# A change to a kernel

A Trainium2 kernel in Tile. Each change is traced through the code before it is run; then its result is given, and at the end why.

## The inputs

From the reference program:

~~~python
D_MODEL = 2048
BATCH = 1
SEQ = 512
DEPTH = 1
DEC_BATCH = 8
DEC_SEQ = 4
PAST_LEN = 2048
PAGE_SIZE = 128
HEAD_DIM = 64
D_CONV = D_MODEL // 2
N_HEADS = (D_MODEL // 2) // HEAD_DIM
D_ATTN = N_HEADS * HEAD_DIM
D_MIX = D_CONV + D_ATTN
CONV_A_WIDTH = 31
DIL_PATTERNS = ((128, 1), (512, 4), (2048, 16))
WIN_MAX = max(w for w, _ in DIL_PATTERNS)
ROPE_THETA = 10000.0
D_FF = 5632
FFN_CONV_WIDTH = 3
EPS = 1e-6
NEG_INF = -1e30
kernel_name = 'hymba_conformer_dilated_convffn_step'
_drawn_inputs = setup_inputs
def setup_inputs(seed: int = 0) -> dict:
    key = jax.random.key(seed)
    ks = jax.random.split(key, 26)
    def nrm(k, shape, s):
        return jax.random.normal(k, shape, jnp.float32) * s
    wb = min(WIN_MAX, PAST_LEN)
    L = DEPTH
    return {
        'x_prompt': nrm(ks[0], (BATCH, SEQ, D_MODEL), 1.0),
        'x_sample': nrm(ks[1], (DEC_BATCH, DEC_SEQ, D_MODEL), 1.0),
        'cache_win_k': nrm(ks[2], (L, DEC_BATCH, wb, N_HEADS, HEAD_DIM), 1.0),
        'cache_win_v': nrm(ks[3], (L, DEC_BATCH, wb, N_HEADS, HEAD_DIM), 1.0),
        'state_conv_a': nrm(ks[4], (L, DEC_BATCH, CONV_A_WIDTH - 1, D_CONV), 0.5),
        'state_ffn_conv': nrm(ks[5], (L, DEC_BATCH, FFN_CONV_WIDTH - 1, 2 * D_FF), 0.5),
        'c_prompt': nrm(ks[6], (BATCH, D_MODEL), 1.0),
        'c_sample': nrm(ks[7], (DEC_BATCH, D_MODEL), 1.0),
        'norm_mix_g': 1.0 + nrm(ks[8], (L, D_MODEL), 0.02),
        'norm_ffn_g': 1.0 + nrm(ks[9], (L, D_MODEL), 0.02),
        'w_ada': nrm(ks[10], (L, D_MODEL, 6 * D_MODEL), 0.5 * D_MODEL ** -0.5),
        'b_ada': nrm(ks[11], (L, 6 * D_MODEL), 0.02),
        'w_in': nrm(ks[12], (L, D_MODEL, 2 * D_CONV + 3 * D_ATTN), D_MODEL ** -0.5),
        'conv_a_w': nrm(ks[13], (L, CONV_A_WIDTH, D_CONV), CONV_A_WIDTH ** -0.5),
        'conv_a_b': nrm(ks[14], (L, D_CONV), 0.02),
        'ln_a_g': 1.0 + nrm(ks[15], (L, D_CONV), 0.02),
        'ln_a_b': nrm(ks[16], (L, D_CONV), 0.02),
        'q_norm_g': 1.0 + nrm(ks[17], (L, HEAD_DIM), 0.02),
        'k_norm_g': 1.0 + nrm(ks[18], (L, HEAD_DIM), 0.02),
        'w_out': nrm(ks[19], (L, D_MIX, D_MODEL), D_MIX ** -0.5),
        'w_up': nrm(ks[20], (L, D_MODEL, 2 * D_FF), D_MODEL ** -0.5),
        'ffn_conv_w': nrm(ks[21], (L, FFN_CONV_WIDTH, 2 * D_FF), FFN_CONV_WIDTH ** -0.5),
        'ffn_conv_b': nrm(ks[22], (L, 2 * D_FF), 0.02),
        'w_down': nrm(ks[23], (L, D_FF, D_MODEL), D_FF ** -0.5),
    }
def setup_inputs(seed=0):
    import zlib
    import numpy as np
    out = dict(_drawn_inputs(seed))
    spreads = {}
    factors = {'norm_mix_g': 2.77,
     'norm_ffn_g': 2.921,
     'conv_a_b': 8.0,
     'ln_a_g': 8.0,
     'ln_a_b': 8.0,
     'q_norm_g': 8.0,
     'k_norm_g': 2.839,
     'ffn_conv_b': 8.0}
    for name, (base, spread) in spreads.items():
        noise = np.random.default_rng([zlib.crc32(name.encode()), seed]).standard_normal(out[name].shape)
        drawn = base * np.exp(spread * noise) if base else spread * noise
        out[name] = __import__('jax').numpy.asarray(drawn.astype(out[name].dtype))
    for name, factor in factors.items():
        out[name] = (out[name] * factor).astype(out[name].dtype)
    return out
~~~

## The kernel

This version passes the check below.

~~~python
from collections import deque
from contextlib import ExitStack
from functools import partial
from itertools import chain
import numpy as np
import concourse.bass as bass
import concourse.tile as tile
from concourse import mybir
F32 = mybir.dt.float32
F32R = mybir.dt.float32r
AF = mybir.ActivationFunctionType
ALU = mybir.AluOpType
AX = mybir.AxisListType
PSUM = bass.MemoryType.PSUM
P = 128
D = 2048
KT = D // P
SEQ = 512
DB = 8
DT = 4
HALF = 272
HP = 256
HS = 16
N_HEADS = 16
HD = 64
NP = N_HEADS // 2
DC = 1024
CT = DC // P
W_CONV = 31
D_FF = 5632
FT = D_FF // P
UT = 2 * FT
PAST = 2048
EPS = 1e-6
NEG = -1e30
PATTERNS = ((128, 1), (512, 4), (2048, 16))
NOLD = 896
NKEY = NOLD + DB * DT
USEG = 2 + SEQ
UW = USEG + DB * (2 + DT)
UN = UW - 2
CHUNK = 4
NCHUNK = FT // CHUNK
RAW_W = 3
RAW_S = 4
W_BUFS = 5
T_BUFS = 4
RATE = 1.85
TAPS = 4
SIDE2 = 4
SIDE3 = 1.4
ADA_STAGES = ([(q, 4 + q) for q in range(4)] + [(8, 9), (10, 11)] +
              [(12 + q, 16 + q) for q in range(4)] + [(20, 21), (22, 23)])
D2D = (PAST - DT) * DC // 8
OFF_IDENT, OFF_ONES, OFF_BLK = 0, 128, 256
OFF_HMASK = 384
C_SMALL = 392
C_ROPE = 2 * 2 * HALF
C_PM = 4 * P
C_SM = NKEY
def sample_positions():
    pos = np.arange(PAST)
    keep = (pos >= PAST - 512) | (pos % 16 < DT)
    return pos[keep]
def log_mult(delta):
    m = np.zeros(delta.shape, np.int64)
    for window, dil in PATTERNS:
        m += (delta >= 0) & (delta <= window) & (delta % dil == 0)
    return np.where(m > 0, 8.0 * np.log(np.maximum(m, 1)), NEG).astype(np.float32)
def token_positions():
    s = np.tile(PAST + np.arange(DT), DB // 2)
    return np.concatenate([np.arange(256), s, np.arange(256, 512), s])
def constants():
    small = np.zeros((P, C_SMALL), np.float32)
    small[:, OFF_IDENT:OFF_IDENT + P] = np.eye(P)
    small[:, OFF_ONES:OFF_ONES + P] = 1.0
    small[:, OFF_BLK:OFF_BLK + P] = np.kron(np.eye(2), np.ones((HD, HD)))
    rows = np.arange(P)
    small[:, OFF_HMASK:OFF_HMASK + 8] = ((rows // DT) % 8)[:, None] == np.arange(8)[None, :]
    half = HD // 2
    inv = np.float32(10000.0) ** (-np.arange(half, dtype=np.float32) / np.float32(half))
    ang = inv.astype(np.float32)[:, None] * token_positions().astype(np.float32)[None, :]
    cos, sin = np.cos(ang).astype(np.float32), np.sin(ang).astype(np.float32)
    rope = np.concatenate([np.tile(cos, (4, 1)), np.tile(np.concatenate([-sin, sin]), (2, 1))], axis=1)
    q = np.arange(P)
    pm = np.concatenate([log_mult(128 * (3 - b) + q[:, None] - q[None, :]) for b in range(4)], axis=1)
    t = rows % DT
    old = log_mult(PAST + t[:, None] - sample_positions()[None, :])
    b = rows // 16
    kb, kt = np.arange(DB * DT) // DT, np.arange(DB * DT) % DT
    new = np.where(b[:, None] == kb[None, :], log_mult(t[:, None] - kt[None, :]), np.float32(NEG))
    sm = np.concatenate([old, new], axis=1)
    return small, rope.astype(np.float32), pm.astype(np.float32), sm.astype(np.float32)
def build(ctx, tc, A):
    nc = tc.nc
    def pool(name, bufs=1, space=None, side=None, to=ctx):
        kw = {"name": name, "bufs": bufs}
        if space is not None:
            kw["space"] = space
        if side is not None:
            kw["side"] = side
        return to.enter_context(tc.tile_pool(**kw))
    pers = pool("pers")
    wp = pool("wp")
    hlp = pool("hlp")
    halfp = pool("halfp", bufs=2)
    ps_main = pool("ps_main", bufs=2, space=PSUM)
    def f32(p, shape, name, **kw):
        return p.tile(shape, F32, name=name, **kw)
    def main_ps():
        return ps_main.tile([P, 2, 512], F32, name="acc")
    def halves(t):
        return t[:, :, 0:HALF]
    def pv(t):
        return t[:, :, 0:HP]
    def sv(t):
        return t[:, :, HP:HALF]
    def sv4(t):
        return t[:, :, HP:HALF].rearrange("p c (b t) -> p c b t", t=DT)
    def strided(view, dims):
        return bass.AP(view.tensor, view.offset, [list(view.ap[0])] + dims)
    def per_batch(ap):
        return ap.rearrange("p (c b o) -> p c b o", c=2, o=1).broadcast_to([P, 2, DB // 2, DT])
    small = f32(pers, [P, C_SMALL], "small")
    nc.scalar.dma_start(small, A["c_small"])
    ident = small[:, OFF_IDENT:OFF_IDENT + P]
    ones = small[:, OFF_ONES:OFF_ONES + P]
    blk = small[:, OFF_BLK:OFF_BLK + P]
    hmask = small[:, OFF_HMASK:OFF_HMASK + 8]
    cin = f32(pers, [P, KT, 9], "cin")
    nc.scalar.dma_start(cin, A["cT"])
    params = f32(pers, [P, 96 + 2 * KT + 2], "params")
    nc.scalar.dma_start(params, A["params"])
    b_ada = params[:, 0:96]
    g_mix = params[:, 96:96 + KT]
    g_ffn = params[:, 96 + KT:96 + 2 * KT]
    cw = f32(pers, [P, CT, W_CONV + 3], "cw")
    nc.scalar.dma_start(cw, A["conv_a"])
    qkg = f32(pers, [P, 4], "qkg")
    nc.scalar.dma_start(qkg, A["qk_g"])
    eps_t = f32(pers, [P, 1], "eps_t")
    nc.vector.memset(eps_t, EPS)
    modT = f32(pers, [P, 96, 9], "modT")
    SH1, SC1, G1, SH2, SC2, G2 = (16 * i for i in range(6))
    silc = cin
    silu_ins = nc.scalar.activation(silc, cin, AF.Silu).ins
    def raw_tile():
        return wp.tile([P, 1024], F32, name="raw_s", bufs=RAW_S)
    def load_w(src):
        raw = wp.tile([P, 1024], F32, name="raw_w", bufs=RAW_W)
        ins = nc.sync.dma_start(raw, src).ins
        return raw.rearrange("p (u a m) -> p u a m", u=2, m=P), ins
    def split_w(r3):
        hi = wp.tile([P, 4, P], F32R, name="whi", bufs=3)
        lo = wp.tile([P, 4, P], F32R, name="wlo", bufs=3)
        split(hi, lo, r3)
        return hi, lo
    def mm3(out, whi, wlo, xhi, xlo, start, stop):
        prods = ((whi, xhi), (whi, xlo), (wlo, xhi))
        for i, (w, x) in enumerate(prods):
            for c in range(2):
                nc.tensor.matmul(out[:, c, 0:HALF], lhsT=w, rhs=x[:, c, :],
                                 start=start and i == 0, stop=stop and i == 2)
    def mm_unit(out, src, xhi, xlo, k0, start, stop):
        raw, ins = load_w(src)
        for u in range(2):
            hi, lo = split_w(raw[:, u])
            for a in range(4):
                k = 4 * u + a
                mm3(out, hi[:, a, :], lo[:, a, :], xhi[:, k0 + k], xlo[:, k0 + k],
                    start and k == 0, stop and k == 7)
        return ins
    def mm_pair_unit(outs, src, xhi, xlo, k0, start, stop):
        raw, _ = load_w(src)
        for u in range(2):
            hi, lo = split_w(raw[:, u])
            for a in range(4):
                k = 2 * u + a // 2
                mm3(outs[a % 2], hi[:, a, :], lo[:, a, :], xhi[:, k0 + k], xlo[:, k0 + k],
                    start and k == 0, stop and k == 3)
    def run(*gens):
        for g in gens:
            for _ in g:
                pass
    background = deque()
    pend = [iter(())]
    def tick(n):
        for _ in range(min(n, len(background))):
            background.popleft()()
    def interleave(main, side, rate, bg):
        due = 0.0
        for n, _ in enumerate(main):
            tick(bg)
            if n % 2:
                next(pend[0], None)
            due += rate
            while due >= 1.0:
                due -= 1.0
                next(side, None)
    def ada_stage(psp, tmp, s):
        ps = psp.tile([P, 512], F32, name="x", bufs=1)
        for kt in range(KT):
            t = raw_tile()
            nc.sync.dma_start(t, A["w_ada"][s, kt])
            for j in range(4):
                nc.tensor.matmul(ps[32 * j:32 * j + 9, 0:256], lhsT=silc[:, kt, :],
                                 rhs=t[:, 256 * j:256 * j + 256], start=kt == 0, stop=kt == KT - 1)
            yield
        st = tmp.tile([P, 256], F32, name="ast", bufs=1)
        nc.gpsimd.memset(st, 0.0)
        for j in range(4):
            nc.scalar.copy(st[32 * j:32 * j + 9, 0:256], ps[32 * j:32 * j + 9, 0:256])
        pt = psp.tile([P, 512], F32, name="m")
        for q in range(2):
            nc.tensor.transpose(pt[:, q * P:(q + 1) * P], st[:, q * P:(q + 1) * P], ident)
        pt_v = pt[:, 0:256].rearrange("p (s j x) -> p j s x", s=2, x=32)
        for u in range(2):
            t0 = 4 * ADA_STAGES[s][u]
            nc.vector.tensor_tensor(
                modT[:, t0:t0 + 4, :].rearrange("p (j s) r -> p j s r", j=2),
                pt_v[:, 2 * u:2 * u + 2, :, 0:9],
                b_ada[:, t0:t0 + 4].rearrange("p (j s o) -> p j s o", j=2, o=1).broadcast_to([P, 2, 2, 9]),
                op=ALU.add)
    def scale_fold(base, gains, k0, n):
        m = modT[:, base + k0:base + k0 + n, :]
        nc.vector.scalar_tensor_tensor(
            m, m, 1.0, gains[:, k0:k0 + n].rearrange("p (k o) -> p k o", o=1).broadcast_to([P, n, 9]),
            op0=ALU.add, op1=ALU.mult)
    def wtile(tmp):
        return tmp.tile([P, 2, HALF], F32, name="w", bufs=W_BUFS)
    def newton(dst, r, v, tmp, add, mul):
        a = wtile(tmp)
        nc.vector.scalar_tensor_tensor(a, v, add, r, op0=ALU.add, op1=ALU.mult)
        nc.vector.scalar_tensor_tensor(a, a, mul, r, op0=ALU.mult, op1=ALU.mult)
        nc.vector.scalar_tensor_tensor(dst, a, 1.5, r, op0=ALU.add, op1=ALU.mult)
    def rstd_from(ps, n, tmp, dst):
        r = wtile(tmp)
        nc.scalar.activation(r, halves(ps), AF.Ln, bias=eps_t[:, 0:1], scale=1.0 / n)
        nc.scalar.activation(r, r, AF.Exp, scale=-0.5)
        newton(dst, r, halves(ps), tmp, n * EPS, -0.5 / n)
    def sumsq(acc, src, tmp, first):
        if first:
            nc.scalar.activation(acc, src, AF.Square)
        else:
            sq = wtile(tmp)
            nc.scalar.activation(sq, src, AF.Square)
            nc.vector.tensor_tensor(acc, acc, sq, op=ALU.add)
    def ones_sum(ps, w, src, start=True, stop=True):
        for c in range(2):
            nc.tensor.matmul(ps[:, c, 0:HALF], lhsT=w, rhs=src[:, c, :], start=start, stop=stop)
    def modulated(xk, rstd, sc, sh, hi, lo, tmp):
        xn = wtile(tmp)
        nc.vector.tensor_tensor(xn, xk, rstd, op=ALU.mult)
        nc.scalar.activation(pv(xn), pv(xn), AF.Identity, bias=modT[:, sh, 0:1], scale=modT[:, sc, 0:1])
        nc.vector.tensor_tensor(sv4(xn), sv4(xn), per_batch(modT[:, sc, 1:9]), op=ALU.mult)
        nc.vector.tensor_tensor(sv4(xn), sv4(xn), per_batch(modT[:, sh, 1:9]), op=ALU.add)
        nc.scalar.copy(hi, xn)
        nc.vector.tensor_tensor(lo, xn, hi.bitcast(F32), op=ALU.subtract)
    def gated_add(dst, ps, gate, tmp):
        nc.vector.scalar_tensor_tensor(pv(dst), pv(ps), modT[:, gate, 0:1], pv(dst),
                                       op0=ALU.mult, op1=ALU.add)
        t = tmp.tile([P, 2, HS], F32, name="tg")
        nc.vector.tensor_tensor(t.rearrange("p c (b t) -> p c b t", t=DT), sv4(ps),
                                per_batch(modT[:, gate, 1:9]), op=ALU.mult)
        nc.vector.tensor_tensor(sv(dst), sv(dst), t, op=ALU.add)
    def split(hi, lo, src):
        nc.scalar.copy(hi, src)
        nc.vector.tensor_tensor(lo, src, hi.bitcast(F32), op=ALU.subtract)
    def hl_tiles():
        return (hlp.tile([P, KT, 2, HALF], F32R, name="hhi"), hlp.tile([P, KT, 2, HALF], F32R, name="hlo"))
    def half_tile():
        return halfp.tile([P, 8, 2, HALF], F32, name="half")
    mid = ctx.enter_context(ExitStack())
    psm = pool("psm", bufs=3, space=PSUM, to=mid)
    with tc.issue_after(silu_ins):
        nc.scalar.preload_act_table_set("natural_log_exp_and_others")
    b1 = mid.enter_context(ExitStack())
    wk = pool("wk", bufs=4, to=b1)
    w_in = A["w_in"]
    rope = f32(wk, [P, 2, 2, HALF], "rope", bufs=1)
    pm = f32(wk, [P, C_PM], "pm", bufs=1)
    mixO = mixA = None
    qs = f32(pers, [P, NP, 2, HS], "qs")
    kn = f32(pers, [P, NP, 2, HS], "kn")
    vn = f32(pers, [P, NP, 2, HS], "vn")
    r1 = mid.enter_context(ExitStack())
    part = f32(pool("partp", to=r1, side="right"), [P, 6, 2, HALF], "part")
    def qkr_tile():
        return wk.tile([P, 2, HALF], F32, name="qkr", bufs=4)
    xh = [half_tile(), half_tile()]
    for i in range(4):
        nc.sync.dma_start(xh[i // 2][:, 4 * (i % 2):4 * (i % 2) + 4], A["xT"][:, 4 * i:4 * i + 4])
    ssum = qkr_tile()
    for k in range(KT):
        sumsq(ssum, xh[k // 8][:, k % 8], wk, k == 0)
    rstd1 = qkr_tile()
    ps = main_ps()
    ones_sum(ps, ones, ssum)
    rstd_from(ps, D, wk, rstd1)
    hhi, hlo = hl_tiles()
    nc.scalar.dma_start(rope, A["c_rope"])
    nc.scalar.dma_start(pm, A["c_pm"])
    for s in range(4):
        run(ada_stage(psm, wk, s))
        scale_fold(SC1, g_mix, 4 * s, 4)
        for k in range(4 * s, 4 * s + 4):
            modulated(xh[k // 8][:, k % 8], rstd1, SC1 + k, SH1 + k, hhi[:, k], hlo[:, k], wk)
        for i in range(3):
            pss = [main_ps(), main_ps()]
            mm_pair_unit(pss, A["w_in0"][i, s], hhi, hlo, 4 * s, True, True)
            for j in range(2):
                dst = part[:, 2 * i + j]
                if s == 0:
                    nc.scalar.copy(dst, halves(pss[j]))
                else:
                    nc.vector.tensor_tensor(dst, halves(pss[j]), dst, op=ALU.add)
    mixO = half_tile()
    def qk_tile(src, n, dst_new, hp):
        sq = wtile(wk)
        nc.scalar.activation(sq, src, AF.Square)
        qg = wtile(wk)
        for s in range(4):
            a, b = 32 * s, 32 * (s ^ 1)
            nc.scalar.copy(qg[a:a + 32], src[b:b + 32])
        r = wtile(wk)
        ss = []
        for c in range(2):
            s_ps = psm.tile([P, 512], F32, name="m")
            nc.tensor.matmul(s_ps[:, 0:HALF], lhsT=blk, rhs=sq[:, c, :], start=True, stop=True)
            nc.scalar.activation(r[:, c], s_ps[:, 0:HALF], AF.Ln, bias=eps_t[:, 0:1], scale=1.0 / HD)
            ss.append(s_ps)
        nc.scalar.activation(r, r, AF.Exp, scale=-0.5)
        for c in range(2):
            nc.vector.scalar_tensor_tensor(sq[:, c], ss[c][:, 0:HALF], HD * EPS, r[:, c], op0=ALU.add, op1=ALU.mult)
        out = qkr_tile()
        nc.vector.scalar_tensor_tensor(out, src, qkg[:, n:n + 1], rope[:, 0], op0=ALU.mult, op1=ALU.mult)
        nc.vector.scalar_tensor_tensor(qg, qg, qkg[:, 2 + n:3 + n], rope[:, 1], op0=ALU.mult, op1=ALU.mult)
        nc.vector.scalar_tensor_tensor(sq, sq, -0.5 / HD, r, op0=ALU.mult, op1=ALU.mult)
        nc.vector.scalar_tensor_tensor(r, sq, 1.5, r, op0=ALU.add, op1=ALU.mult)
        nc.vector.tensor_tensor(out, out, qg, op=ALU.add)
        nc.vector.tensor_tensor(out, out, r, op=ALU.mult)
        nc.gpsimd.tensor_copy(dst_new[:, hp], sv(out))
        return out
    def attn_prompt(hp, qr, kr, vt):
        for qi in range(4):
            n = P * (qi + 1)
            pts = []
            for par in range(2):
                rows = slice(HD * par, HD * par + HD)
                s_ps = psm.tile([P, 512], F32, name="m")
                lq = qr[rows, qi // 2, P * (qi % 2):P * (qi % 2) + P]
                if qi == 3:
                    nc.tensor.matmul(s_ps, lhsT=lq, rhs=kr[rows, :, 0:HP], start=True, stop=True)
                else:
                    n0 = min(n, HP)
                    nc.tensor.matmul(s_ps[:, 0:n0], lhsT=lq, rhs=kr[rows, 0, 0:n0], start=True, stop=True)
                    if qi == 2:
                        nc.tensor.matmul(s_ps[:, HP:n], lhsT=lq, rhs=kr[rows, 1, 0:P], start=True, stop=True)
                p = wk.tile([P, 512], F32, name="t2k", bufs=T_BUFS)
                st = wk.tile([P, 3], F32, name="st", bufs=8)
                nc.vector.tensor_tensor_reduce(p[:, 0:n], s_ps[:, 0:n], pm[:, 512 - n:512], scale=1.0,
                                               scalar=-3.0e38, op0=ALU.add, op1=ALU.max, accum_out=st[:, 0:1])
                nc.vector.tensor_scalar(st[:, 1:2], st[:, 0:1], -0.125, None, op0=ALU.mult)
                nc.scalar.activation(p[:, 0:n], p[:, 0:n], AF.Exp, bias=st[:, 1:2], scale=0.125, accum_out=st[:, 2:3])
                nc.vector.reciprocal(st[:, 0:1], st[:, 2:3])
                nc.vector.tensor_scalar(p[:, 0:n], p[:, 0:n], st[:, 0:1], None, op0=ALU.mult)
                t_ps = psm.tile([P, 512], F32, name="m")
                for kj in range(qi + 1):
                    nc.tensor.transpose(t_ps[:, P * kj:P * kj + P], p[:, P * kj:P * kj + P], ident)
                pt = wk.tile([P, 512], F32, name="t2k", bufs=T_BUFS)
                nc.scalar.copy(pt[:, 0:n], t_ps[:, 0:n])
                pts.append(pt)
            o_ps = psm.tile([P, 512], F32, name="m")
            for kj in range(qi + 1):
                for par in range(2):
                    rows = slice(HD * par, HD * par + HD)
                    nc.tensor.matmul(o_ps[rows, 0:P], lhsT=vt[:, kj, rows],
                                     rhs=pts[par][:, P * kj:P * kj + P], start=kj == 0, stop=kj == qi,
                                     skip_group_check=True)
            nc.scalar.copy(mixO[:, hp, qi // 2, P * (qi % 2):P * (qi % 2) + P], o_ps[:, 0:P])
            yield
    def project(t):
        if t < 6:
            return part[:, t]
        ps = main_ps()
        mm_unit(ps, w_in[t, 0], hhi, hlo, 0, True, False)
        yield
        mm_unit(ps, w_in[t, 1], hhi, hlo, 8, False, True)
        src = wtile(wk)
        nc.scalar.copy(src, halves(ps))
        yield
        return src
    def qkv(hp):
        src = yield from project(3 * hp)
        qr = qk_tile(src, 0, qs, hp)
        src = yield from project(3 * hp + 1)
        kr = qk_tile(src, 1, kn, hp)
        nc.scalar.dma_start(A["o_k_p"][hp], pv(kr))
        vT = yield from project(3 * hp + 2)
        nc.scalar.dma_start(A["o_v_p"][hp], pv(vT))
        nc.gpsimd.tensor_copy(vn[:, hp], sv(vT))
        run(pend[0])
        vt = wk.tile([P, 4, P], F32, name="vt", bufs=1)
        t_ps = psm.tile([P, 512], F32, name="m")
        for kj in range(4):
            nc.tensor.transpose(t_ps[:, P * kj:P * kj + P],
                                vT[:, kj // 2, P * (kj % 2):P * (kj % 2) + P], ident)
        nc.scalar.copy(vt.rearrange("p a b -> p (a b)"), t_ps)
        pend[0] = attn_prompt(hp, qr, kr, vt)
        yield
    def finish_attention():
        yield from pend[0]
    def ada_rest(stages, psp, tmp):
        for s in stages:
            yield from ada_stage(psp, tmp, s)
    def gate_tile(ps_g):
        sig = wtile(wk)
        sig_ins = nc.scalar.activation(sig, halves(ps_g), AF.Sigmoid).ins
        with tc.issue_after(sig_ins):
            nc.scalar.preload_act_table_set("natural_log_exp_and_others")
        return sig
    def conv_tile(i, ps_v, sig):
        g_p = r2p.tile([P, 30 + SEQ], F32, name="g_p", bufs=2)
        g_s = r2p.tile([P, DB, 30 + DT], F32, name="g_s", bufs=2)
        nc.gpsimd.memset(g_p[:, 0:30], 0.0)
        nc.scalar.dma_start(g_s, A["state_a"][i])
        nc.vector.tensor_tensor(g_p[:, 30:].rearrange("p (c n) -> p c n", c=2), pv(ps_v), pv(sig), op=ALU.mult)
        nc.vector.tensor_tensor(g_s.rearrange("p (c b) w -> p c b w", c=2)[:, :, :, 30:],
                                sv4(ps_v), sv4(sig), op=ALU.mult)
        acc = mixA[:, i]
        pa = pv(acc)
        def win(j):
            return g_p[:, j:j + SEQ].rearrange("p (c n) -> p c n", c=2)
        def tap(j):
            nc.vector.scalar_tensor_tensor(pa, win(j), cw[:, i, j:j + 1], pa, op0=ALU.mult, op1=ALU.add)
        def sample(c):
            pr = wk.tile([P, 4, DT, W_CONV + 1], F32, name="t2k", bufs=T_BUFS)
            win_s = strided(g_s[:, 4 * c:4 * c + 4, :], [[30 + DT, 4], [1, DT], [1, W_CONV]])
            taps = cw[:, i, 0:W_CONV].rearrange("p (a o j) -> p a o j", a=1, o=1).broadcast_to([P, 4, DT, W_CONV])
            nc.vector.tensor_tensor(pr[:, :, :, 0:W_CONV], win_s, taps, op=ALU.mult)
            nc.vector.tensor_reduce(sv4(acc)[:, c], pr[:, :, :, 0:W_CONV], axis=AX.X, op=ALU.add)
            if c:
                nc.vector.tensor_scalar(sv(acc), sv(acc), cw[:, i, W_CONV:W_CONV + 1], None, op0=ALU.add)
                nc.scalar.dma_start(A["o_ca_s"][i], g_s)
        nc.scalar.activation(pa, win(0), AF.Identity, bias=cw[:, i, W_CONV:W_CONV + 1], scale=cw[:, i, 0:1])
        nc.scalar.dma_start(A["o_ca_p"][i], g_p[:, SEQ:])
        background.extend(partial(sample, c) for c in range(2))
        background.extend(partial(tap, j) for j in range(1, W_CONV))
    def conv_group(i):
        sig = None
        for t in (1, 0):
            ps = main_ps()
            for h in range(2):
                mm_unit(ps, w_in[24 + 2 * i + t, h], hhi, hlo, 8 * h, h == 0, h == 1)
                if h and t:
                    sig = gate_tile(ps)
                elif h:
                    conv_tile(i, ps, sig)
                yield
    hk = NOLD // 2
    def attn_sample(j):
        vnew = r2p.tile([DB * DT, 2, 256], F32, name="vnew")
        t_ps = psm.tile([P, 512], F32, name="m")
        for n in range(2):
            nc.tensor.transpose(t_ps[0:32, P * n:P * n + P], vn[:, 2 * j + n].rearrange("p c n -> p (c n)"), ident)
        for n in range(2):
            nc.scalar.copy(vnew[:, n], t_ps[0:32, 0:256])
        qb = r2p.tile([P, DB, 2, 32], F32, name="qb")
        nc.gpsimd.memset(qb, 0.0)
        for n in range(2):
            for par in range(2):
                rows = slice(HD * par, HD * par + HD)
                for o in range(2):
                    col = 16 * o + (2 * n + par) * DT
                    nc.gpsimd.tensor_copy(qb.rearrange("p (b o) n x -> p b o n x", o=2)[rows, :, o, n, col:col + DT],
                                          qs[rows, 2 * j + n].rearrange("p c (b o t) -> p (c b) o t", o=2, t=DT)[:, :, o])
        p = r2p.tile([P, NKEY], F32, name="p")
        st = wk.tile([P, 6], F32, name="sst", bufs=2)
        for h in range(2):
            w = hk + 32 * h
            s_ps = psm.tile([P, 512], F32, name="x", bufs=1)
            for o in range(2):
                for n in range(2):
                    ks = []
                    for u in range(2):
                        t = raw_tile()
                        nc.sync.dma_start(t[:, 0:2 * hk], A["kT_c"][j, h, o, n, u])
                        ks += [t[:, 0:hk], t[:, hk:2 * hk]]
                    for g in range(4):
                        nc.tensor.matmul(s_ps[32 * g:32 * g + 32, 0:hk], lhsT=qb[:, 2 * g + o, n, :],
                                         rhs=ks[g], start=o == 0 and n == 0, stop=o == 1 and n == 1,
                                         skip_group_check=True)
                    if h:
                        for g in range(4):
                            nc.tensor.matmul(s_ps[32 * g:32 * g + 32, hk:w], lhsT=qb[:, 2 * g + o, n, :],
                                             rhs=kn[:, 2 * j + n].rearrange("p c n -> p (c n)"),
                                             start=False, stop=o == 1 and n == 1, skip_group_check=True)
                yield
            nc.vector.tensor_tensor_reduce(p[:, h * hk:h * hk + w], s_ps[:, 0:w], smk[:, h * hk:h * hk + w], scale=1.0,
                                           scalar=st[:, 0:1] if h else -3.0e38, op0=ALU.add, op1=ALU.max,
                                           accum_out=st[:, 2 * h:2 * h + 1])
        nc.vector.tensor_scalar(st[:, 3:4], st[:, 2:3], -0.125, None, op0=ALU.mult)
        nc.scalar.activation(p, p, AF.Exp, bias=st[:, 3:4], scale=0.125, accum_out=st[:, 4:5])
        nc.vector.reciprocal(st[:, 5:6], st[:, 4:5])
        nc.vector.tensor_scalar(p, p, st[:, 5:6], None, op0=ALU.mult)
        yield
        o_ps = psm.tile([P, 512], F32, name="x", bufs=1)
        for kt in range(8):
            w = P if kt < 7 else 32
            if kt % 4 == 0:
                t_ps = psm.tile([P, 512], F32, name="m")
                for q in range(4):
                    wq = P if kt + q < 7 else 32
                    nc.tensor.transpose(t_ps[0:wq, P * q:P * q + P], p[:, P * (kt + q):P * (kt + q) + wq], ident)
                pT = wk.tile([P, 512], F32, name="t2k", bufs=T_BUFS)
                if kt == 0:
                    nc.scalar.copy(pT, t_ps)
                else:
                    nc.scalar.copy(pT[:, 0:384], t_ps[:, 0:384])
                    nc.scalar.copy(pT[0:32, 384:512], t_ps[0:32, 384:512])
            rhs = []
            for u in range(2):
                if kt < 7:
                    t = raw_tile()
                    nc.sync.dma_start(t, A["v_c"][j, kt, u])
                    rhs += [t[:, 0:512], t[:, 512:1024]]
                else:
                    rhs += [vnew.rearrange("p a b -> p (a b)")] * 2
            for g in range(4):
                c0 = P * (kt % 4) + 32 * g
                nc.tensor.matmul(o_ps[32 * g:32 * g + 32, :], lhsT=pT[0:w, c0:c0 + 32], rhs=rhs[g],
                                 start=kt == 0, stop=kt == 7)
            yield
        om = wk.tile([P, 8, HD], F32, name="t2k", bufs=T_BUFS)
        nc.vector.tensor_tensor(om, o_ps.rearrange("p (h d) -> p h d", d=HD),
                                hmask.rearrange("p (h o) -> p h o", o=1).broadcast_to([P, 8, HD]), op=ALU.mult)
        od = wk.tile([P, HD], F32, name="t2k", bufs=T_BUFS)
        nc.vector.tensor_reduce(od, om.rearrange("p h d -> p d h"), axis=AX.X, op=ALU.add)
        t_ps = psm.tile([P, 512], F32, name="m")
        nc.tensor.transpose(t_ps[0:HD, 0:P], od, ident)
        src = t_ps[0:HD, 0:P].rearrange("p (c b n r t) -> p c b n r t", c=2, n=2, r=2, t=DT)
        for n in range(2):
            for par in range(2):
                nc.scalar.copy(sv4(mixO[HD * par:HD * par + HD, 2 * j + n]), src[:, :, :, n, par, :])
        yield
    run(qkv(0), qkv(1))
    r1.close()
    mixA = half_tile()
    r2 = mid.enter_context(ExitStack())
    r2p = pool("r2", to=r2, side="right")
    smk = f32(r2p, [P, C_SM], "smk")
    nc.scalar.dma_start(smk, A["c_sm"])
    side = chain(ada_rest(range(4, 6), psm, wk), attn_sample(0), ada_rest(range(6, 8), psm, wk), attn_sample(1),
                 ada_rest(range(8, 10), psm, wk), attn_sample(2))
    seq = [("a", 0), ("h", 2), ("a", 1), ("h", 3), ("a", 2), ("h", 4), ("a", 3), ("h", 5), ("a", 4), ("h", 6),
           ("a", 5), ("a", 6), ("a", 7), ("h", 7)]
    interleave(chain.from_iterable(conv_group(i) if k == "a" else qkv(i) for k, i in seq), side, RATE, TAPS)
    run(side)
    tick(len(background))
    ps = main_ps()
    for i in range(CT):
        ones_sum(ps, ones, mixA[:, i], start=i == 0, stop=i == CT - 1)
    mean = wtile(wk)
    nc.scalar.activation(mean, halves(ps), AF.Copy, scale=-1.0 / DC)
    ps = main_ps()
    for i in range(CT):
        nc.vector.tensor_tensor(mixA[:, i], mixA[:, i], mean, op=ALU.add)
        sq = wtile(wk)
        nc.scalar.activation(sq, mixA[:, i], AF.Square)
        ones_sum(ps, ones, sq, start=i == 0, stop=i == CT - 1)
    rstd = wtile(wk)
    rstd_from(ps, DC, wk, rstd)
    mhi, mlo = hl_tiles()
    for i in range(CT):
        nc.vector.tensor_tensor(mixA[:, i], mixA[:, i], rstd, op=ALU.mult)
        silu_ins = nc.scalar.activation(mixA[:, i], mixA[:, i], AF.Silu, bias=cw[:, i, W_CONV + 2:W_CONV + 3],
                                        scale=cw[:, i, W_CONV + 1:W_CONV + 2]).ins
        split(mhi[:, i], mlo[:, i], mixA[:, i])
    with tc.issue_after(silu_ins):
        nc.scalar.preload_act_table_set("natural_log_exp_and_others")
    x2 = [half_tile()]
    nc.scalar.dma_start(x2[0], A["xT"][:, 0:8])
    def gated(m, ps, tmp):
        gated_add(x2[m // 8][:, m % 8], ps, G1 + m, tmp)
    def first_pair(h, tmp):
        pss = [main_ps(), main_ps()]
        for q in range(2):
            mm_pair_unit(pss, A["w_out0"][2 * h + q], mhi, mlo, 8 * h + 4 * q, q == 0, q == 1)
            yield
        for j in range(2):
            gated(j, pss[j], tmp)
    def conv_half():
        yield from first_pair(0, wk)
        for m in range(2, 8):
            ps = main_ps()
            mm_unit(ps, A["w_out"][m, 0], mhi, mlo, 0, True, True)
            gated(m, ps, wk)
            yield
    side = chain(finish_attention(), attn_sample(3))
    interleave(conv_half(), side, SIDE2, 0)
    run(side)
    scale_fold(SC2, g_ffn, 0, KT)
    nc.scalar.dma_start(A["o_k_n"], kn)
    nc.scalar.dma_start(A["o_v_n"], vn)
    for i in range(CT):
        split(mhi[:, 8 + i], mlo[:, 8 + i], mixO[:, i])
    r2.close()
    b1.close()
    o1 = mid.enter_context(ExitStack())
    op = pool("op", bufs=4, to=o1)
    x2.append(half_tile())
    nc.scalar.dma_start(x2[1], A["xT"][:, 8:16])
    ssum2 = op.tile([P, 2, HALF], F32, name="ssum", bufs=1)
    def rest():
        yield from first_pair(1, op)
        for m in range(2):
            sumsq(ssum2, x2[0][:, m], op, m == 0)
        for m in range(2, KT):
            ps = main_ps()
            for h in range(1 if m < 8 else 0, 2):
                mm_unit(ps, A["w_out"][m, h], mhi, mlo, 8 * h, h == 0 or m < 8, h == 1)
                yield
            gated(m, ps, op)
            sumsq(ssum2, x2[m // 8][:, m % 8], op, False)
    side = ada_rest(range(10, 12), psm, op)
    interleave(rest(), side, SIDE3, 0)
    run(side)
    rstd2 = op.tile([P, 2, HALF], F32, name="rstd", bufs=1)
    ps = main_ps()
    ones_sum(ps, ones, ssum2)
    rstd_from(ps, D, op, rstd2)
    h2hi, h2lo = hl_tiles()
    for k in range(KT):
        modulated(x2[k // 8][:, k % 8], rstd2, SC2 + k, SH2 + k, h2hi[:, k], h2lo[:, k], op)
    mid.close()
    fs = ctx.enter_context(ExitStack())
    psf = pool("psf", bufs=2, space=PSUM, to=fs)
    fp = pool("fp", bufs=1, to=fs)
    fw = f32(fp, [P, UT, 4], "fw")
    nc.scalar.dma_start(fw, A["ffn_conv"])
    copies = [(n, b, i) for n in "kv" for b in range(DB) for i in range(8)]
    turn = [0]
    def ffn_ps():
        turn[0] += 1
        if turn[0] % 2:
            return main_ps()
        return psf.tile([P, 2, 512], F32, name="acc2")
    def shift_cache(ins, n=1):
        for _ in range(n):
            if copies:
                name, b, i = copies.pop(0)
                with tc.issue_after(ins):
                    nc.sync.dma_start(
                        A[f"o_{name}_s"][b, i * D2D:(i + 1) * D2D].rearrange("(p f) -> p f", p=P),
                        A[f"cache_{name}"][b, DT * DC + i * D2D:DT * DC + (i + 1) * D2D].rearrange("(p f) -> p f", p=P))
    def up_conv(m, st_in, tails, slot, ps=None):
        if ps is None:
            ps = ffn_ps()
            for h in range(2):
                ins = mm_unit(ps, A["w_up"][m, h], h2hi, h2lo, 8 * h, h == 0, h == 1)
                if h:
                    shift_cache(ins)
        us = fp.tile([P, UW], F32, name="us", bufs=2)
        seg = us[:, USEG:].rearrange("p (b w) -> p b w", w=2 + DT)
        nc.gpsimd.memset(us[:, 0:2], 0.0)
        nc.gpsimd.tensor_copy(seg[:, :, 0:2], st_in[:, slot])
        nc.scalar.copy(us[:, 2:USEG].rearrange("p (c n) -> p c n", c=2), pv(ps))
        nc.scalar.copy(us[:, USEG:].rearrange("p (c b w) -> p c b w", c=2, w=2 + DT)[:, :, :, 2:], sv4(ps))
        nc.gpsimd.tensor_copy(tails[:, slot, 0, :], us[:, SEQ:SEQ + 2])
        nc.gpsimd.tensor_copy(tails[:, slot, 1:9, :], seg[:, :, DT:DT + 2])
        acc = fp.tile([P, UN], F32, name="ca", bufs=2)
        nc.scalar.activation(acc, us[:, 0:UN], AF.Identity, bias=fw[:, m, 3:4], scale=fw[:, m, 0:1])
        for j in (1, 2):
            nc.vector.scalar_tensor_tensor(acc, us[:, j:j + UN], fw[:, m, j:j + 1], acc, op0=ALU.mult, op1=ALU.add)
        return acc
    acts = {}
    def up_pair(f, st_in, tails, j):
        pss = (None, None)
        if f == 0:
            pss = (ffn_ps(), ffn_ps())
            for q in range(4):
                mm_pair_unit(pss, A["w_up0"][q], h2hi, h2lo, 4 * q, q == 0, q == 3)
        gt = up_conv(f, st_in, tails, 2 * j, pss[0])
        vl = up_conv(FT + f, st_in, tails, 2 * j + 1, pss[1])
        nc.scalar.activation(gt, gt, AF.Silu)
        a = fp.tile([P, 2, HALF], F32, name="a", bufs=1)
        nc.vector.tensor_tensor(pv(a), gt[:, 0:SEQ].rearrange("p (c n) -> p c n", c=2),
                                vl[:, 0:SEQ].rearrange("p (c n) -> p c n", c=2), op=ALU.mult)
        def smp(t):
            return strided(t[:, USEG:UN], [[24, 2], [6, 4], [1, DT]])
        nc.vector.tensor_tensor(sv4(a), smp(gt), smp(vl), op=ALU.mult)
        hi = fp.tile([P, 2, HALF], F32R, name="ahi", bufs=6)
        lo = fp.tile([P, 2, HALF], F32R, name="alo", bufs=6)
        split(hi, lo, a)
        acts[f] = (hi, lo)
    def down(c, last):
        for mp in range(8):
            raw, ins = load_w(A["w_down"][c, mp])
            if mp % 2:
                shift_cache(ins)
            for j in range(2):
                m = 2 * mp + j
                hi, lo = split_w(raw[:, j])
                ps = ffn_ps()
                for k in range(CHUNK):
                    ahi, alo = acts[CHUNK * c + k]
                    mm3(ps, hi[:, k, :], lo[:, k, :], ahi, alo, k == 0, k == CHUNK - 1)
                xm = x2[m // 8][:, m % 8]
                gated_add(xm, ps, G2 + m, fp)
                if last:
                    nc.scalar.dma_start(A["o_y"][m], xm)
    for c in range(NCHUNK):
        st_in = fp.tile([P, 2 * CHUNK, DB, 2], F32, name="st_in", bufs=2)
        nc.scalar.dma_start(st_in, A["state_f"][c])
        tails = fp.tile([P, 2 * CHUNK, 9, 2], F32, name="tails", bufs=2)
        for j in range(CHUNK):
            up_pair(CHUNK * c + j, st_in, tails, j)
            if c and j == 1:
                down(c - 1, False)
        nc.scalar.dma_start(A["o_fc"][c], tails)
    down(NCHUNK - 1, True)
    assert not copies
def tok(xp, xs):
    s = xs.reshape(DB * DT, -1)
    return np.concatenate([xp[0:256], s[0:16], xp[256:512], s[16:32]], axis=0)
def untok(y):
    p = np.concatenate([y[0:256], y[272:528]], axis=0)
    s = np.concatenate([y[256:272], y[528:544]], axis=0)
    return p, s
def chan(a, n):
    return np.asarray(a).reshape(n, P).T
def kernel(**inputs):
    import concourse.bacc as _bacc
    from concourse.bass_utils import run_bass_kernel_spmd as _run
    I = {k: np.asarray(v) for k, v in inputs.items()}
    small, rope, pm, sm = constants()
    def units(w, tiles):
        a = w.reshape(2, 8, P, -1, P)
        a = a.transpose(3, 0, 2, 1, 4)
        return np.ascontiguousarray(a[tiles].reshape(len(tiles), 2, P, 8 * P))
    xT = np.ascontiguousarray(tok(I["x_prompt"][0], I["x_sample"]).T.reshape(KT, P, 2, HALF).transpose(1, 0, 2, 3))
    c9 = np.concatenate([I["c_prompt"], I["c_sample"]], axis=0)
    cT = np.ascontiguousarray(c9.T.reshape(KT, P, 9).transpose(1, 0, 2))
    params = np.concatenate([chan(I["b_ada"][0], 96), chan(I["norm_mix_g"][0], KT), chan(I["norm_ffn_g"][0], KT),
                             np.zeros((P, 2), np.float32)], axis=1)
    conv_a = np.concatenate([I["conv_a_w"][0], I["conv_a_b"], I["ln_a_g"], I["ln_a_b"]], axis=0)
    conv_a = np.ascontiguousarray(conv_a.T.reshape(CT, P, W_CONV + 3).transpose(1, 0, 2))
    ffn_conv = np.concatenate([I["ffn_conv_w"][0], I["ffn_conv_b"]], axis=0)
    ffn_conv = np.ascontiguousarray(ffn_conv.T.reshape(UT, P, 4).transpose(1, 0, 2))
    qk_g = np.stack([np.tile(np.roll(g, s), 2) for s in (0, HD // 2) for g in (I["q_norm_g"][0], I["k_norm_g"][0])],
                    axis=1)
    def pair_units(w, pairs):
        a = w.reshape(4, 4, P, -1, P)[:, :, :, pairs]
        return np.ascontiguousarray(a.transpose(3, 0, 2, 1, 4, 5).reshape(len(pairs), 4, P, 8 * P))
    a_tiles = [t for i in range(CT) for t in (i, CT + i)]
    qkv_tiles = [16 + 8 * n + hp for hp in range(NP) for n in range(3)]
    w_in = units(I["w_in"][0], np.array(qkv_tiles + a_tiles))
    w_in0 = pair_units(I["w_in"][0], np.array(qkv_tiles[:6]).reshape(3, 2))
    w_out0 = pair_units(I["w_out"][0], np.array([[0, 1]]))[0]
    w_up0 = pair_units(I["w_up"][0], np.array([[0, FT]]))[0]
    w_ada = I["w_ada"][0].reshape(KT, P, 24, 512)[:, :, np.array(ADA_STAGES)]
    w_ada = np.ascontiguousarray(w_ada.transpose(2, 0, 1, 3, 4).reshape(len(ADA_STAGES), KT, P, 1024))
    w_out = units(I["w_out"][0], np.arange(16))
    w_up = units(I["w_up"][0], np.arange(UT))
    w_down = I["w_down"][0].reshape(NCHUNK, CHUNK, P, 8, 2, P).transpose(0, 3, 2, 4, 1, 5)
    w_down = np.ascontiguousarray(w_down.reshape(NCHUNK, 8, P, 8 * P))
    sa = I["state_conv_a"][0].transpose(2, 0, 1).reshape(CT, P, DB, 30)
    state_a = np.zeros((CT, P, DB, 30 + DT), np.float32)
    state_a[..., 0:30] = sa
    sf = I["state_ffn_conv"][0].transpose(2, 0, 1).reshape(2, NCHUNK, CHUNK, P, DB, 2)
    state_f = np.ascontiguousarray(sf.transpose(1, 3, 2, 0, 4, 5).reshape(NCHUNK, P, 2 * CHUNK, DB, 2))
    pos = sample_positions()
    kc, vc = I["cache_win_k"][0], I["cache_win_v"][0]
    kT_c = kc[:, pos].transpose(0, 2, 3, 1).reshape(DB, 4, 2, P, 2, NOLD // 2)
    kT_c = kT_c.reshape(2, 2, 2, 4, 2, P, 2, NOLD // 2)
    kT_c = np.ascontiguousarray(kT_c.transpose(3, 6, 2, 4, 0, 5, 1, 7).reshape(4, 2, 2, 2, 2, P, NOLD))
    v_c = vc[:, pos].reshape(2, 4, 7, P, 4, 256)
    v_c = np.ascontiguousarray(v_c.transpose(4, 2, 0, 3, 1, 5).reshape(4, 7, 2, P, 4 * 256))
    arrays = {
        "c_small": small, "c_rope": rope.reshape(P, 2, 2, HALF), "c_pm": pm, "c_sm": sm,
        "xT": xT, "cT": cT, "params": params, "conv_a": conv_a, "ffn_conv": ffn_conv, "qk_g": qk_g,
        "w_ada": w_ada, "w_in": w_in, "w_in0": w_in0, "w_out0": w_out0, "w_up0": w_up0, "w_out": w_out, "w_up": w_up, "w_down": w_down,
        "state_a": state_a, "state_f": state_f, "kT_c": kT_c, "v_c": v_c,
        "cache_k": kc.reshape(DB, PAST * DC), "cache_v": vc.reshape(DB, PAST * DC),
    }
    arrays = {k: np.ascontiguousarray(v) for k, v in arrays.items()}
    outs = {
        "o_y": (KT, P, 2, HALF), "o_k_p": (NP, P, 2, HP), "o_v_p": (NP, P, 2, HP),
        "o_k_n": (P, NP, 2, HS), "o_v_n": (P, NP, 2, HS),
        "o_ca_p": (CT, P, 30), "o_ca_s": (CT, P, DB, 30 + DT),
        "o_fc": (NCHUNK, P, 2 * CHUNK, 9, 2),
        "o_k_s": (DB, (PAST - DT) * DC), "o_v_s": (DB, (PAST - DT) * DC),
    }
    nc = _bacc.Bacc("TRN2", target_bir_lowering=False, num_devices=1)
    aps = {k: nc.dram_tensor(k, a.shape, mybir.dt.from_np(a.dtype), kind="ExternalInput").ap()
           for k, a in arrays.items()}
    for k, s in outs.items():
        aps[k] = nc.dram_tensor(k, s, F32, kind="ExternalOutput").ap()
    with tile.TileContext(nc, schedule_with_timeline_sim=True) as tc, ExitStack() as ctx:
        build(ctx, tc, aps)
    r = _run(nc, [arrays], core_ids=[0]).results[0]
    R = {k: np.asarray(r[k]) for k in outs}
    yp, ys = untok(R["o_y"].reshape(D, 2 * HALF).T)
    def heads(a):
        return np.ascontiguousarray(a.reshape(DC, SEQ).T.reshape(1, 1, SEQ, N_HEADS, HD))
    def new_rows(a):
        return a.reshape(2, HD, NP, DB, DT).transpose(3, 4, 2, 0, 1).reshape(DB, DT, N_HEADS, HD)
    def window(old, new):
        return np.concatenate([old.reshape(DB, PAST - DT, N_HEADS, HD), new_rows(new)], axis=1)[None]
    fc = R["o_fc"].reshape(NCHUNK, P, CHUNK, 2, 9, 2).transpose(4, 5, 3, 0, 2, 1).reshape(9, 2, 2 * D_FF)
    return (
        np.ascontiguousarray(yp)[None], np.ascontiguousarray(ys).reshape(DB, DT, D),
        heads(R["o_k_p"]), heads(R["o_v_p"]),
        np.ascontiguousarray(R["o_ca_p"].reshape(DC, 30).T)[None, None],
        np.ascontiguousarray(fc[0])[None, None],
        window(R["o_k_s"], R["o_k_n"]), window(R["o_v_s"], R["o_v_n"]),
        np.ascontiguousarray(R["o_ca_s"].reshape(DC, DB, 30 + DT)[:, :, DT:].transpose(1, 2, 0))[None],
        np.ascontiguousarray(fc[1:9])[None],
    )
~~~

## The check

Each version is built for the chip and then run in the instruction-level simulator with its race detector on. The run must end, and the outputs must be finite and agree with the reference within bounds. A version can fail by a data race, a semaphore race, a deadlock, NaN or inf, wrong values, a read of memory that it has not written, or a refusal by the build. The simulator fills memory that was never written with NaN and refuses most reads of bytes that still belong to an earlier tile. Tile gives a tile its slot at its first write; tiles of one tag take their slots in the order in which the code first writes them, while other ready work may be reordered; a deadlock over slots is found when the kernel is built.

## Change 1, to the kernel above

~~~diff
--- before.py
+++ after.py
@@ -45,9 +45,11 @@
 RAW_S = 4
 W_BUFS = 5
 T_BUFS = 4
-RATE = 1.85
-TAPS = 4
+RATE = 2
+TAPS = 5
+TAPS_END = 6
 SIDE2 = 4
+PLAN = "a0 a1 h2 a2 h3 a3 h4 a4 h5 a5 h6 a6 a7"
 SIDE3 = 1.4
 ADA_STAGES = ([(q, 4 + q) for q in range(4)] + [(8, 9), (10, 11)] +
               [(12 + q, 16 + q) for q in range(4)] + [(20, 21), (22, 23)])
@@ -153,7 +155,7 @@
     def split_w(r3):
         hi = wp.tile([P, 4, P], F32R, name="whi", bufs=3)
         lo = wp.tile([P, 4, P], F32R, name="wlo", bufs=3)
-        split(hi, lo, r3)
+        pace[0] = split(hi, lo, r3)
         return hi, lo
     def mm3(out, whi, wlo, xhi, xlo, start, stop):
         prods = ((whi, xhi), (whi, xlo), (wlo, xhi))
@@ -184,9 +186,12 @@
                 pass
     background = deque()
     pend = [iter(())]
+    heads = set()
+    pace = [None]
     def tick(n):
         for _ in range(min(n, len(background))):
-            background.popleft()()
+            with tc.issue_after(pace[0]):
+                background.popleft()()
     def interleave(main, side, rate, bg):
         due = 0.0
         for n, _ in enumerate(main):
@@ -265,7 +270,7 @@
         nc.vector.tensor_tensor(sv(dst), sv(dst), t, op=ALU.add)
     def split(hi, lo, src):
         nc.scalar.copy(hi, src)
-        nc.vector.tensor_tensor(lo, src, hi.bitcast(F32), op=ALU.subtract)
+        return nc.vector.tensor_tensor(lo, src, hi.bitcast(F32), op=ALU.subtract).ins
     def hl_tiles():
         return (hlp.tile([P, KT, 2, HALF], F32R, name="hhi"), hlp.tile([P, KT, 2, HALF], F32R, name="hlo"))
     def half_tile():
@@ -360,10 +365,10 @@
                 st = wk.tile([P, 3], F32, name="st", bufs=8)
                 nc.vector.tensor_tensor_reduce(p[:, 0:n], s_ps[:, 0:n], pm[:, 512 - n:512], scale=1.0,
                                                scalar=-3.0e38, op0=ALU.add, op1=ALU.max, accum_out=st[:, 0:1])
-                nc.vector.tensor_scalar(st[:, 1:2], st[:, 0:1], -0.125, None, op0=ALU.mult)
+                nc.scalar.mul(st[:, 1:2], st[:, 0:1], -0.125)
                 nc.scalar.activation(p[:, 0:n], p[:, 0:n], AF.Exp, bias=st[:, 1:2], scale=0.125, accum_out=st[:, 2:3])
                 nc.vector.reciprocal(st[:, 0:1], st[:, 2:3])
-                nc.vector.tensor_scalar(p[:, 0:n], p[:, 0:n], st[:, 0:1], None, op0=ALU.mult)
+                nc.scalar.mul(p[:, 0:n], p[:, 0:n], st[:, 0:1])
                 t_ps = psm.tile([P, 512], F32, name="m")
                 for kj in range(qi + 1):
                     nc.tensor.transpose(t_ps[:, P * kj:P * kj + P], p[:, P * kj:P * kj + P], ident)
@@ -407,6 +412,7 @@
                                 vT[:, kj // 2, P * (kj % 2):P * (kj % 2) + P], ident)
         nc.scalar.copy(vt.rearrange("p a b -> p (a b)"), t_ps)
         pend[0] = attn_prompt(hp, qr, kr, vt)
+        heads.add(hp)
         yield
     def finish_attention():
         yield from pend[0]
@@ -459,12 +465,8 @@
                 yield
     hk = NOLD // 2
     def attn_sample(j):
-        vnew = r2p.tile([DB * DT, 2, 256], F32, name="vnew")
-        t_ps = psm.tile([P, 512], F32, name="m")
-        for n in range(2):
-            nc.tensor.transpose(t_ps[0:32, P * n:P * n + P], vn[:, 2 * j + n].rearrange("p c n -> p (c n)"), ident)
-        for n in range(2):
-            nc.scalar.copy(vnew[:, n], t_ps[0:32, 0:256])
+        while not {2 * j, 2 * j + 1} <= heads and j < 3:
+            yield
         qb = r2p.tile([P, DB, 2, 32], F32, name="qb")
         nc.gpsimd.memset(qb, 0.0)
         for n in range(2):
@@ -507,6 +509,13 @@
         o_ps = psm.tile([P, 512], F32, name="x", bufs=1)
         for kt in range(8):
             w = P if kt < 7 else 32
+            if kt == 4:
+                vnew = r2p.tile([DB * DT, 2, 256], F32, name="vnew")
+                t_ps = psm.tile([P, 512], F32, name="m")
+                for n in range(2):
+                    nc.tensor.transpose(t_ps[0:32, P * n:P * n + P], vn[:, 2 * j + n].rearrange("p c n -> p (c n)"), ident)
+                for n in range(2):
+                    nc.scalar.copy(vnew[:, n], t_ps[0:32, 0:256])
             if kt % 4 == 0:
                 t_ps = psm.tile([P, 512], F32, name="m")
                 for q in range(4):
@@ -552,10 +561,16 @@
     nc.scalar.dma_start(smk, A["c_sm"])
     side = chain(ada_rest(range(4, 6), psm, wk), attn_sample(0), ada_rest(range(6, 8), psm, wk), attn_sample(1),
                  ada_rest(range(8, 10), psm, wk), attn_sample(2))
-    seq = [("a", 0), ("h", 2), ("a", 1), ("h", 3), ("a", 2), ("h", 4), ("a", 3), ("h", 5), ("a", 4), ("h", 6),
-           ("a", 5), ("a", 6), ("a", 7), ("h", 7)]
-    interleave(chain.from_iterable(conv_group(i) if k == "a" else qkv(i) for k, i in seq), side, RATE, TAPS)
+    interleave(chain.from_iterable(conv_group(int(k[1])) if k[0] == "a" else qkv(int(k[1])) for k in PLAN.split()),
+               side, RATE, TAPS)
     run(side)
+    side = attn_sample(3)
+    for n, _ in enumerate(qkv(7)):
+        tick(TAPS_END)
+        next(pend[0], None)
+        if n > 3:
+            for _ in range(4):
+                next(side)
     tick(len(background))
     ps = main_ps()
     for i in range(CT):
@@ -596,7 +611,7 @@
             mm_unit(ps, A["w_out"][m, 0], mhi, mlo, 0, True, True)
             gated(m, ps, wk)
             yield
-    side = chain(finish_attention(), attn_sample(3))
+    side = chain(finish_attention(), side)
     interleave(conv_half(), side, SIDE2, 0)
     run(side)
     scale_fold(SC2, g_ffn, 0, KT)
~~~

### Trace

1. The hunks in order.
 - Constants: `RATE` 1.85 to 2, `TAPS` 4 to 5, new `TAPS_END = 6` and `PLAN`.
 - `split_w` stores the return of `split` in `pace[0]`.
 - New `heads = set()` and `pace = [None]`; `tick` pops each item under `tc.issue_after(pace[0])`.
 - `split` returns its VectorE instruction.
 - `attn_prompt`: two `nc.vector.tensor_scalar` become `nc.scalar.mul`, on `st` (tag "st") and `p` (tag "t2k").
 - `qkv` adds `heads.add(hp)`.
 - `attn_sample`: the `vnew` block (PSUM tag "m", pool `r2p`) moves to `kt == 4`; a waiting loop on `heads` stands at the top.
 - `seq` becomes `PLAN`; `qkv(7)` gets its own loop, which also advances `attn_sample(3)`.
 - The later `side` chains `finish_attention()` with the part-run generator.

2. `pace[0]` is None at first. Can a `tick` meet None? Items enter `background` only in `conv_tile`, after `run(qkv(0), qkv(1))`. Before that, `mm_pair_unit` on `w_in0` calls `split_w`, so `pace[0]` is a real instruction. With an empty deque the loop body does not run. Closed.

3. Can the new NoSync edge form a cycle? The edge runs from a `lo` subtraction already traced to a tap or `sample` instruction traced later, on the same engine. The subtraction waits for a "wlo" slot (3 slots), freed by matmuls traced earlier, and those wait on earlier consumers of "acc". A cycle needs some tile whose slot is freed only by code written after the next first write. That depends on the counts of g_p and g_s, next.

4. Counts for `g_p` and `g_s`, `bufs=2`. Each `conv_tile` queues 2 + 30 = 32 items, at the fourth yield of its group. Ticks take 5 per step; `qkv(hp)` for hp >= 2 yields 2 + 2 + 2 + 1 = 7 times.
 - a0: 32 queued, then 27.
 - a1: three ticks leave 12; 32 more give 44, then 39. Tiles 0 and 1 fill both slots.
 - h2: 35 popped, 4 left.
 - a2: the first tick empties the queue before `conv_tile(2)` writes its `g_p`. Tile 0's readers are all written already. Then 27.
 - h3: 27 to 0. The same holds for a3/h4, a4/h5, a5/h6.
 - a6: 27. a7: 12, then 44, then 39.
 - The `qkv(7)` loop pops 6 × 7 = 42, so all 39 go.
No third `g_p` is written while items of the first are unpopped. `tick(len(background))` has nothing left, and `mixA` is complete before the layer norm. Closed; step 3 closes with it.

5. Does the waiting loop end? `not {2 * j, 2 * j + 1} <= heads and j < 3` parses as (not subset) and (j < 3). Heads 0 and 1 are added by `run(qkv(0), qkv(1))`, 2 to 6 by the plan. When `run(side)` drains, j = 2 needs 4 and 5, both present. For j = 3 the test is false at once. Each wait yields, so `interleave` proceeds. The `heads` in `kernel` is a local function of another scope. Closed by `heads.add(hp)` before the final yield.

6. `attn_sample(3)` skips the guard. Are its inputs written before its reads? The yields of `qkv(7)` are: n=0, 1 in the q projection; n=2, 3 in k; n=4, 5 in v; n=6 at the end. Resuming after n=1 runs `qk_tile(src, 0, qs, 7)`; resuming after n=3 runs `qk_tile(src, 1, kn, 7)`. The side starts at `n > 3`, so `qs[:, 7]` and `kn[:, 7]` are already traced. Head 6 is from the plan. Tile orders the reads by access history.
The yields of `attn_sample`: four for (h, o), one after the softmax, eight for kt, one last, 14 in all. n=4 takes the four score steps; n=5 takes softmax and kt 0, 1, 2; n=6 takes kt 3, 4, 5, 6. `vnew` is built at kt 4, so at n=6. `vn[:, 7]` is written by `nc.gpsimd.tensor_copy(vn[:, hp], sv(vT))` on resuming after n=5. The write precedes the read, which is what moving `vnew` achieves. Twelve bare `next(side)` calls out of 14 raise no StopIteration.

7. The suspended generator holds tiles across the layer norm: `o_ps` (tag "x", one bank slot), `pT` (one "t2k" slot of 4), `vnew`. Does any later first write need them before kt 7 is traced?
 - "x": its only other users are `ada_stage` and `attn_sample`. Stages 10 and 11 start after `run(side)`. Layer norm and `conv_half` use `main_ps`.
 - "t2k": `finish_attention` runs the rest of `attn_prompt(7)` first. Per qi it writes p0, pt0, p1, pt1. p0 is freed by its transposes before pt0 or p1 need more; the peak is pt0, p1, pt1, three tiles. With `pT` that is exactly 4.
 - "vnew", "p", "qb": no other writer remains; `r2.close()` comes after `run(side)`.
Does p0 of the next qi fit? pt0 and pt1 are freed by that qi's `o_ps` matmuls, already traced. The queue is empty, so no `pr` competes. Closed, with no spare slot.

8. Inside `qkv(7)`: at n=5 and n=6 the held `pT` meets `pr` from ticks, one slot each. `attn_prompt(6)` advances on odd steps; a6 and a7 give eight steps, four of them odd, so its four qi are done or finished by the `next(pend[0], None)` calls. At n=6 `pend[0]` is `attn_prompt(7)` and runs qi 0, peak three plus `pT` = 4. "qkr": qr6, kr6, qr7, kr7 fill 4 slots; no fifth. "w": `qk_tile` holds src, sq, qg, r = 4 of 5; the sample steps use none. "vt" with one slot: `run(pend[0])` precedes the new `vt`. Closed.

9. PSUM tag "m", 3 slots. At kt 4 the `vnew` tile is read by scalar copies, then the next `t_ps` takes another slot; none crosses a yield. The name `t_ps` is rebound before the transposes of `p`. Bank totals are unchanged: 3 + 1 + 4 = 8.

10. `nc.scalar.mul(st[:, 1:2], st[:, 0:1], -0.125)` is a plain ScalarE multiply in SBUF, followed by an Exp reading it as bias; Tile orders that pair. `nc.scalar.mul(p, p, st[:, 0:1])` passes a `[P, 1]` operand. Is that legal? The Trainium skill's ScalarE page lets ACTIVATE take its scale as a per-partition pointer, and the kernel already does so with `scale=modT[:, sc, 0:1]`. That the `mul` wrapper takes an AP is not printed; it is a residual risk. On table sets, the skill lists copy and identity as fillers in every set, so no wrong table follows. The values equal the VectorE form to rounding.

11. Final part: `chain(finish_attention(), side)` finishes prompt head 7, then kt 7 and the `mixO` writes. `run(side)` precedes the split of `mixO` into `mhi[:, 8 + i]`. `hl_tiles()` for `mhi` reuses the "hhi" slot after every `qkv(7)` projection is traced. `x2[0]` takes `mixA`'s slot after its splits, while `mixO` keeps the other. Closed.

12. No fault follows from the trace. The riskiest new access is the read of `vn[:, 7]` for `vnew` from a generator that skips the guard; it is closed by `if kt == 4:` falling at n=6, after the `vn[:, hp]` copy. Next come the exactly full "t2k" tag in step 7 and the AP operand of `nc.scalar.mul`. The forecast is a pass.

Verdict before the run: it passes the check (chance of passing: 88 in 100).

### Result

The version passed the check.

## Why change 1 passed

A near version produced NaN or inf:

~~~text
NonfiniteError: m_8502 has 4096 nan elements, 50%
~~~

From that version to this one (the hunks that bear on the fault; 5 others are left out):

~~~diff
--- before.py
+++ after.py
@@ -466,10 +468,4 @@
         while not {2 * j, 2 * j + 1} <= heads and j < 3:
             yield
-        vnew = r2p.tile([DB * DT, 2, 256], F32, name="vnew")
-        t_ps = psm.tile([P, 512], F32, name="m")
-        for n in range(2):
-            nc.tensor.transpose(t_ps[0:32, P * n:P * n + P], vn[:, 2 * j + n].rearrange("p c n -> p (c n)"), ident)
-        for n in range(2):
-            nc.scalar.copy(vnew[:, n], t_ps[0:32, 0:256])
         qb = r2p.tile([P, DB, 2, 32], F32, name="qb")
         nc.gpsimd.memset(qb, 0.0)
@@ -514,4 +510,11 @@
         for kt in range(8):
             w = P if kt < 7 else 32
+            if kt == 4:
+                vnew = r2p.tile([DB * DT, 2, 256], F32, name="vnew")
+                t_ps = psm.tile([P, 512], F32, name="m")
+                for n in range(2):
+                    nc.tensor.transpose(t_ps[0:32, P * n:P * n + P], vn[:, 2 * j + n].rearrange("p c n -> p (c n)"), ident)
+                for n in range(2):
+                    nc.scalar.copy(vnew[:, n], t_ps[0:32, 0:256])
             if kt % 4 == 0:
                 t_ps = psm.tile([P, 512], F32, name="m")
~~~

The riskiest place is `attn_sample(3)`, which skips the guard through `j < 3` and starts at `n > 3`, while `qkv(7)` is still being traced. `vn[:, 7]` is written by `nc.gpsimd.tensor_copy(vn[:, hp], sv(vT))`, traced only on resuming after n=5. With `vnew` built under `if kt == 4:`, its transposes are traced at n=6: four score steps at n=4, softmax and kt 0 to 2 at n=5, kt 3 to 6 at n=6. The read therefore follows the write, and Tile orders the pair.

The near version built `vnew` at the top of `attn_sample`, hence at n=4. Its transpose of `vn[:, 2 * j + n]` for head 7 was traced before any write, so no dependency on the copy existed and the simulator's NaN fill was read. The message fits: `t_ps[0:32, 0:256]` is 8192 elements, and 4096, 50%, is the one 32 by 128 transpose of head 7. That pairing is likely, since the message names only the tile.

Rule, from the Tile notes and the code: dependencies come from the access history as traced, so a read written before its producer waits for nothing. In the kernel before the change the same top lines were safe: `attn_sample(3)` was chained after `interleave` had traced all of `("h", 7)`.

On a chip. No chip run of this version is shown, and a pass in the simulator leaves that open.

The trace in hindsight. Step 6 decided it. Step 7 is false at "the peak is pt0, p1, pt1, three tiles": p1's last readers are its transposes, traced before pt1's copy, so two must be live and three with `pT`; "exactly 4" and "with no spare slot" fail too, and so does step 12's "exactly full". Step 8 repeats it in "peak three plus `pT` = 4", and is false at "At n=5 and n=6 the held `pT` meets `pr` from ticks": the queue of 39 is 7 taps of a6, then a7's two `sample` items; six popped at n=0 leave one tap ahead, so both `sample` items pop at n=1. Step 10 rested on an unprinted wrapper; the pass settles that `nc.scalar.mul` takes a `[P, 1]` operand in this build.

To carry over. When a generator is started before its producer generator has finished, count the yields of both and check that each read is traced after the write of the same slice, here `vn[:, 7]`.
